# A change to a kernel

A Trainium2 kernel in Tile. Each change is traced through the code before it is run; then its result is given, and at the end why.

## The inputs

From the reference program:

~~~python
D_MODEL = 1024
BATCH = 1
SEQ = 256
DEPTH = 2
CHUNK = 64
Q_BLOCK = 128
RMS_EPS = 1e-6
D_FF = 2816
POOL_WINDOWS = (2, 4, 8, 16)
POOL_GROUP = D_MODEL // 8
POOL_WIDTH = POOL_GROUP * len(POOL_WINDOWS)
FOX_HEADS = 8
FOX_HEAD_DIM = D_MODEL // (2 * FOX_HEADS)
FOX_WIDTH = FOX_HEADS * FOX_HEAD_DIM
AB_IN = POOL_WIDTH + 3 * FOX_WIDTH + FOX_HEADS
AB_MIX = POOL_WIDTH + FOX_WIDTH
MLA_HEADS = 16
MLA_NOPE = 64
MLA_ROPE = 32
MLA_V = 64
MLA_Q_LORA = 256
MLA_KV_LORA = 128
MLA_IN = MLA_Q_LORA + MLA_KV_LORA + MLA_ROPE
ROPE_THETA = 10000.0
N_EVEN = (DEPTH + 1) // 2
N_ODD = DEPTH // 2
N_A_LAYERS = DEPTH // 2
N_B_LAYERS = DEPTH - N_A_LAYERS
EPS = 1e-6
NEG = -1e30
M_HEADS = 8
M_DV = D_MODEL // M_HEADS
M_DQK = M_DV // 2
M_CHUNK = 64
N_QH = 16
N_KVH = 4
HEAD_DIM = 64
CMP_BLOCK = 32
CMP_STRIDE = 16
CMP_HIDDEN = 256
SEL_BLOCK = 64
SEL_TOPK = 16
WINDOW = 512
Q_BLOCK_2 = 64
FORCE_SCORE = 1e4
_drawn_inputs = setup_inputs
def setup_inputs(seed=0):
    out = dict(first_inputs(seed))
    for name, value in second_inputs(seed + 1).items():
        if name != "x":
            out[name + "_2"] = value
    return out
def setup_inputs(seed=0):
    import zlib
    import numpy as np
    out = dict(_drawn_inputs(seed))
    spreads = {}
    factors = {'mla_q_norm': 6.131,
     'mla_kv_norm': 4.02,
     'ffn_norm_2': 3.245,
     'a_g_head_2': 5.45,
     'kv_norm_2': 8.0,
     'cmp_pe_2': 8.0,
     'k_norm_2': 8.0,
     'b_q_norm_2': 8.0}
    for name, (base, spread) in spreads.items():
        noise = np.random.default_rng([zlib.crc32(name.encode()), seed]).standard_normal(out[name].shape)
        drawn = base * np.exp(spread * noise) if base else spread * noise
        out[name] = __import__('jax').numpy.asarray(drawn.astype(out[name].dtype))
    for name, factor in factors.items():
        out[name] = (out[name] * factor).astype(out[name].dtype)
    return out
~~~

## The kernel

This version passes the check below. Parts that the changes do not touch are left out, as marked.

~~~python
from contextlib import ExitStack
import numpy as np
import concourse.bass as bass
import concourse.tile as tile
from concourse import mybir
from concourse._compat import with_exitstack
F32 = mybir.dt.float32
F32R = mybir.dt.float32r
BF = mybir.dt.bfloat16
I32 = mybir.dt.int32
AF = mybir.ActivationFunctionType
ALU = mybir.AluOpType
AX = mybir.AxisListType
PSUM = bass.MemoryType.PSUM
P = 128
T = 256
D = 1024
DFF = 2816
UNIT = 1024
NRAW = 4
NSPL = 8
EPS = 1e-6
NEG = -1e30
# ... lines 24 to 30 stand in the diff
def _constants():
    c = np.zeros((P, C_N), np.float32)
    p = np.arange(P)
    c[:, C_ID:C_ID + P] = np.eye(P)
    c[:, C_TRI:C_TRI + P] = p[:, None] <= p[None, :]
    c[:, C_ONE:C_ONE + P] = 1.0
    c[:, C_MC:C_MC + P] = np.where(p[None, :] > p[:, None], NEG, 0.0)
    c[:, C_MT:C_MT + P] = np.where(p[:, None] > p[None, :], NEG, 0.0)
    c[:, C_MM:C_MM + P] = np.where(p[None, :] // 64 > p[:, None] // 64, NEG, 0.0)
    for t in range(2):
        j = np.arange(16)
        ok = (j[None, :] < 15) & (16 * j[None, :] + 31 <= t * P + p[:, None])
        c[:, C_CMP + 16 * t:C_CMP + 16 * t + 16] = np.where(ok, 0.0, NEG)
    for h in range(8):
        c[[h, 32 + h, 64 + h], C_SEL + h] = 1.0
    c[:, C_V31] = p >= 31
    frq = (10000.0 ** (-np.arange(0, 32, 2) / 32)).astype(np.float32)
# ... lines 48 to 53 stand in the diff
        self.hi, self.lo, self.k0, self.n = hi, lo, k0, n
    def at(self, k, a, b):
        o = (k - self.k0) * self.n
        return self.hi[:, o + a:o + b], self.lo[:, o + a:o + b]
class K:
    def __init__(self, tc, ctx):
        self.tc, self.nc, self.ctx = tc, tc.nc, ctx
        e = ctx.enter_context
        self.cst = e(tc.tile_pool(name="cst", bufs=1))
        self.raw = e(tc.tile_pool(name="raw", bufs=NRAW))
        self.spl = e(tc.tile_pool(name="spl", bufs=NSPL))
        self.xt = e(tc.tile_pool(name="xt", bufs=2))
        self.tmp = e(tc.tile_pool(name="tmp", bufs=2))
        self.mm = e(tc.tile_pool(name="mm", bufs=6, space=PSUM))
        self.tr = e(tc.tile_pool(name="tr", bufs=2, space=PSUM))
        self.plan, self.made = [], []
        self.used = self.freed = 0
    def mat(self, w, c0, c1, k0, k1):
        n = c1 - c0
        if (k1 - k0) * n > UNIT:
            for k in range(k0, k1, UNIT // n):
                self.mat(w, c0, c1, k, k + UNIT // n)
            return
        src = w[k0 * P:k1 * P, c0:c1].rearrange("(c p) n -> p c n", p=P)
        self.plan.append(((k1 - k0) * n, k0, n, [(lambda r: r.rearrange("p (c n) -> p c n", n=n), src)], None))
    def pump(self, n=NSPL):
        nc = self.nc
        while len(self.made) < len(self.plan) and len(self.made) < self.freed + n:
            size, k0, n, srcs, cuts = self.plan[len(self.made)]
            raw = self.raw.tile([P, UNIT], F32, name="raw")
            for view, ap in srcs:
                nc.sync.dma_start(view(raw[:, :size]), ap)
            hi = self.spl.tile([P, UNIT], F32R, name="whi")
            lo = self.spl.tile([P, UNIT], F32R, name="wlo")
            for dst, src in cuts or [(lambda a: a, lambda a: a)]:
                h, l, r = dst(hi[:, :size]), dst(lo[:, :size]), src(raw[:, :size])
                nc.scalar.copy(h, r)
                nc.vector.tensor_sub(l, r, h.bitcast(F32))
            self.made.append(Unit(hi, lo, k0, n))
    def take(self):
        self.pump()
        self.used += 1
        return self.made[self.used - 1]
    def free(self, n=None):
        self.freed = self.used if n is None else self.freed + n
        self.pump()
    def mm3(self, out, x, w, start, stop):
        mm = self.nc.tensor.matmul
        (xh, xl), (wh, wl) = x, w
        mm(out, xh, wh, start=start, stop=False)
        mm(out, xh, wl, start=False, stop=False)
        mm(out, xl, wh, start=False, stop=stop)
    def ws3(self, out, w, x, start, stop):
        mm = self.nc.tensor.matmul
        (xh, xl), (wh, wl) = x, w
        mm(out, wh, xh, start=start, stop=False)
        mm(out, wh, xl, start=False, stop=False)
        mm(out, wl, xh, start=False, stop=stop)
    def pair(self):
        return self.xt.tile([P, 8, T], F32R, name="xh"), self.xt.tile([P, 8, T], F32R, name="xl")
    def bank(self):
        return self.mm.tile([P, 512], F32, name="bank")
    def tbank(self):
        return self.tr.tile([P, 512], F32, name="tbank")
    def rsqrt(self, out, x, n, scale=1.0, eps=0.0, v=None):
        shape = [P, *n] if isinstance(n, tuple) else [P, n]
        u, a, y = (self.tmp.tile(shape, F32, name=f"rs{c}{'x'.join(map(str, shape[1:]))}") for c in "uay")
        v = v or self.nc.gpsimd
        v.tensor_scalar(u, x, 0.5 * scale, 0.5 * eps, op0=ALU.mult, op1=ALU.add)
        v.tensor_scalar(y.bitcast(I32), u.bitcast(I32), -0.5, float(0x5ef759df - 2 ** 31), op0=ALU.mult, op1=ALU.add)
        for it in range(3):
            o = y if it < 2 else out
            if n == 1:
                v.tensor_scalar(a, y, y, u, op0=ALU.mult, op1=ALU.mult)
                v.tensor_scalar(o, a, -1.5, y, op0=ALU.add, op1=ALU.mult)
                continue
            v.tensor_mul(a, y, y)
            v.tensor_mul(a, a, u)
            v.tensor_scalar(a, a, -1.5, None, op0=ALU.add)
            v.tensor_mul(o, a, y)
    def split(self, hi, lo, src):
        self.nc.scalar.copy(hi, src)
        self.nc.vector.tensor_sub(lo, src, hi.bitcast(F32))
    def rms(self, rs, src, n, gain=None):
        nc = self.nc
        junk = self.tmp.tile([P, D], BF, name="junk", bufs=1)
        nc.scalar.activation(junk[:, :n], src, AF.Square, accum_out=rs)
        self.rsqrt(rs, rs, 1, 1.0 / n, EPS)
# ... lines 142 to 145 left out
    def turn(self, t, q):
        nc = self.nc
        xh, xl, _, gain, _ = self.nx
        o = slice(t * P, (t + 1) * P)
        c = slice(q * 4, q * 4 + 4)
        with self.first_up():
            ps = self.tbank().rearrange("p (c n) -> p c n", c=4)
            for i in range(4):
                nc.tensor.transpose(ps[:, i, :], self.H[:, t, (q * 4 + i) * P:(q * 4 + i + 1) * P], self.ident)
            xg = self.tmp.tile([P, 4, P], F32, name="xg")
            nc.vector.tensor_mul(xg, ps, gain[:, c].unsqueeze(2).to_broadcast([P, 4, P]))
            self.split(xh[:, c, o], xl[:, c, o], xg)
    def lead(self, rs=None):
# ... lines 159 to 161 left out
        xh, xl = self.pair()
        self.known = rs is not None
        if rs is None:
            rs = self.tmp.tile([P, 2], F32, name="rs")
        self.nx = (xh, xl, rs, *self.gains.pop(0))
    def scales(self, t):
        _, _, rs, _, final = self.nx
# ... lines 169 to 179 left out
        r1 = pool.tile([P, 2], F32, name="r1", bufs=2)
        self.rms(r1[:, 0:1], h, D)
        junk = self.tmp.tile([P, D], BF, name="junk", bufs=1)
        nc.scalar.activation(junk, g, AF.Square, scale=r1[:, 0:1], accum_out=r1[:, 1:2])
        self.rsqrt(r, r1[:, 1:2], 1, 1.0 / D, EPS)
        nc.vector.tensor_mul(r, r, r1[:, 0:1])
        nc.scalar.mul(h, g, r1[:, 0:1])
    def first(self, us, dots, then=None):
        n = len(us) // 4
        with self.in_order():
            for i, u in enumerate(us):
                dots(u, 0)
                if i in (n - 1, 2 * n - 1):
                    self.turn(1, (i + 1) // n - 1)
            self.scales(1)
            for i, u in enumerate(us):
                dots(u, 1)
                self.free(1)
                if then and i == n:
                    then()
    def tail(self, us, dots, add, then={}):
        self.lead()
        with self.in_order():
# ... lines 203 to 207 left out
            with self.first_up():
                for n in range(2):
                    add(0, n)
# ... lines 211 to 213 left out
            for i, u in enumerate(us[:k]):
                for n in range(2):
                    dots(u, 1, n)
                if i < 2 and self.nx:
                    self.turn(0, i)
                self.free(1)
            if self.nx:
                self.scales(0)
            for n in range(2):
                for u in us[k:]:
                    dots(u, 1, n)
                with self.first_up():
                    add(1, n)
                if not self.nx:
                    self.store(1, n)
        self.free()
# ... lines 230 to 232 left out
    def rows(self, cols, out=None):
        nc = self.nc
        ps = self.tbank()[:, :T]
# ... lines 236 to 250 left out
    def ffn(self, hooks=None, then=None):
        nc = self.nc
        xh, xl, rs = self.nx[:3]
        tk = [slice(0, P), slice(P, T)]
        with ExitStack() as ctx:
# ... lines 256 to 262 left out
            def act(j, t, g, u, w):
                s = self.tmp.tile([P, 512], F32, name="sil")
                nc.scalar.activation(s[:, :w], g, AF.Silu, scale=rs[:, t:t + 1])
                nc.vector.scalar_tensor_tensor(s[:, :w], u, rs[:, t:t + 1], s[:, :w], op0=ALU.mult, op1=ALU.mult)
                def turn():
                    n = w // P
                    pt = self.tbank().rearrange("p (c n) -> p c n", c=4)
                    for c in range(n):
                        nc.tensor.transpose(pt[:, c, :], s[:, c * P:(c + 1) * P], self.ident)
                    self.split(hh[:, j * 4:j * 4 + n, tk[t]], hl[:, j * 4:j * 4 + n, tk[t]], pt[:, :n, :])
# ... lines 273 to 311 left out
            def add(t, n):
# ... lines 313 to 326 left out
        for _ in self.mixer(yh, yl, then):
            pass
    def mixer(self, yh, yl, then={}):
# ... lines 330 to 344 left out
        def add(t, n):
# ... lines 346 to 359 left out
        r = self.tmp.tile([P, 512], F32, name="sil")[:8].rearrange("p (a t) -> p a t", a=2)
# ... lines 361 to 370 left out
        ps = self.tbank()
# ... lines 372 to 375 left out
    def attention(self, pool, heads, q, k, v, yh, yl, y0, mask, extra=None, scale=None, fill=None):
        nc = self.nc
        mm = nc.tensor.matmul
        pairs = heads // 2
        S = {}
# ... lines 381 to 416 left out
        def turn(p):
            e0, e1 = S[p]
            S[p] = []
            for j in range(2):
                pt = self.tbank()[:, :384]
                nc.tensor.transpose(pt[:, 0:P], e0[:, j], self.ident)
                nc.tensor.transpose(pt[:, P:T], e1[:, j, :P], self.ident)
                nc.tensor.transpose(pt[:, T:384], e1[:, j, P:], self.ident)
                et = pool.tile([P, 384], F32, name="et", bufs=3)
                (nc.vector.tensor_copy if j else nc.scalar.copy)(et, pt)
                S[p].append(et)
        def values(p):
            po = self.bank()[:, :T]
            for j in range(2):
                h = 2 * p + j
                et = S[p][j]
# ... lines 433 to 445 left out
        self.drain(self.mixer(yh, yl), pairs, turn, values, True)
    def drain(self, out, pairs, turn, values, order=False):
# ... lines 448 to 457 left out
        for _ in out:
# ... lines 459 to 469 left out
    def cols3(self, xh, xl, n, us=None, c0=0, free=True):
# ... lines 471 to 479 left out
    def col(self, xh, xl):
        u = self.take()
        ps = self.bank()[:, :T]
        for k in range(8):
            self.ws3(ps, u.at(k, 0, P), (xh[:, k, :], xl[:, k, :]), k == 0, k == 7)
        self.free()
        return ps
    def fox(self, bias):
        nc = self.nc
        xh, xl, rs = self.nx[:3]
        with ExitStack() as ctx:
# ... lines 491 to 508 left out
            qT = pool.tile([P, 4, T], F32, name="qT")
# ... lines 510 to 514 left out
            sums = pool.tile([P, 2, 16 + T], F32, name="sums")
# ... lines 516 to 531 left out
                df = self.tmp.tile([P, 512], F32, name="sil")[:, :T]
# ... lines 533 to 550 left out
                    y = self.tmp.tile([P, 512], F32, name="sil")[:, :T]
# ... lines 552 to 574 left out
    def rope_tables(self, positions):
# ... lines 576 to 579 left out
        with self.tc.tile_pool(name="rope", bufs=1) as pool:
# ... lines 581 to 605 left out
        sw = self.tmp.tile([P, 512], F32, name="sil")[:, :T]
# ... lines 607 to 610 left out
    def mla(self):
        nc = self.nc
        xh, xl, rs = self.nx[:3]
        with ExitStack() as ctx:
# ... lines 615 to 622 left out
            rq = pool.tile([P, 2], F32, name="rq")
# ... lines 624 to 630 left out
            def latent_kv(t):
# ... lines 632 to 636 left out
                def turn():
                    pt = self.tbank()[:, :P]
                    nc.tensor.transpose(ptr[:32, o], cn[:, t, 384:], self.ident)
                    nc.tensor.transpose(pt, cn[:, t, 256:384], self.ident)
                    nc.scalar.mul(ch[:, 2, o], pt, gc[:, 2:3])
                    nc.vector.scalar_tensor_tensor(cl[:, 2, o], pt, gc[:, 2:3], ch[:, 2, o].bitcast(F32), op0=ALU.mult,
                                                   op1=ALU.subtract)
                return turn
            def latent_q(t):
                o = slice(t * P, (t + 1) * P)
                nc.vector.tensor_copy(cn[:, t, :256], pq[t])
                def turn():
                    pt = self.tbank()[:, :T].rearrange("p (c n) -> p c n", c=2)
                    for c in range(2):
                        nc.tensor.transpose(pt[:, c, :], cn[:, t, c * P:(c + 1) * P], self.ident)
                    for c in range(2):
                        nc.scalar.mul(ch[:, c, o], pt[:, c], gc[:, c:c + 1])
                        nc.vector.scalar_tensor_tensor(cl[:, c, o], pt[:, c], gc[:, c:c + 1], ch[:, c, o].bitcast(F32),
                                                       op0=ALU.mult, op1=ALU.subtract)
# ... lines 656 to 689 left out
            qT = pool.tile([96, 16, T], F32, name="qT")
            kT = pool.tile([96, 16, T], F32, name="kT")
            v = pool.tile([P, 2, 1024], F32, name="v")
            def queries(i):
                us = [self.take(), self.take()]
                def dots(a):
                    ps = self.bank()[:, :T]
                    for z, u in enumerate(us):
                        self.ws3(ps, u.at(z, a, a + P), (ch[:, z, :], cl[:, z, :]), z == 0, z == 1)
                    return ps
                for c in range(2):
                    ps = dots(512 + c * P)
                    qr = self.tmp.tile([P, 512], F32, name="sil")[:, :T]
                    sw = self.rope(qr, ps, P)
                    for j in range(4):
                        o = slice(32 * j, 32 * j + 32)
                        (nc.gpsimd if j > 1 else nc.vector).tensor_add(qT[64:96, 8 * i + 4 * c + j, :], qr[o], sw[o])
                    for z in range(2):
                        ps = dots((2 * c + z) * P)
                        h = 8 * i + 4 * c + 2 * z
                        nc.scalar.copy(qT[:64, h, :], ps[:64])
                        (nc.vector.tensor_copy if z else nc.scalar.copy)(qT[:64, h + 1, :], ps[64:])
                if i:
                    self.free()
# ... lines 714 to 752 left out
    def dots2(self, xh, xl, ps, u, t, n0, n1):
        for k in range(u.k0, min(u.k0 + UNIT // u.n, 8)):
            self.mm3(ps, (xh[:, k, t * P:(t + 1) * P], xl[:, k, t * P:(t + 1) * P]), u.at(k, n0, n1), k == 0, k == 7)
    def tok3(self, xh, xl, ps, us, n0, n1):
        for t in range(2):
            for u in us:
                self.dots2(xh, xl, ps[t], u, t, n0, n1)
    def mlstm(self, bias):
        nc = self.nc
        mm = nc.tensor.matmul
        xh, xl, rs = self.nx[:3]
        with ExitStack() as ctx:
# ... lines 765 to 771 left out
            def gate(t, c, ps):
                o = sg[:, t, c:c + ps.shape[-1]]
                nc.scalar.activation(o, ps, AF.Tanh, scale=hs[:, t:t + 1])
                nc.gpsimd.tensor_scalar(o, o, 0.5, 0.5, op0=ALU.mult, op1=ALU.add)
# ... lines 776 to 783 left out
            def decay():
# ... lines 785 to 794 left out
                pa = self.tbank()
# ... lines 796 to 836 left out
            S = {}
# ... lines 838 to 858 left out
            def finish(pn, h0, n):
                r = pool.tile([P, 4, 2, 3], F32, name="hr", bufs=2)[:, :, :, :n]
                num = [x.rearrange("p (h d) -> p h d", d=129)[:, :n, :128] for x in pn]
                for t in range(2):
# ... lines 863 to 865 left out
                    sq = pool.tile([P, 3, P], F32, name="sq", bufs=2)
# ... lines 867 to 879 left out
            def turn(h0, n):
                c = slice(h0, h0 + n)
                for t in range(2):
                    o = slice(t * P, (t + 1) * P)
                    ps = self.tbank().rearrange("p (c n) -> p c n", c=4)[:, :n]
                    for i in range(n):
                        nc.tensor.transpose(ps[:, i, :], y[:, t, (h0 + i) * P:(h0 + i + 1) * P], self.ident)
                    xg = self.tmp.tile([P, 4, P], F32, name="xg")[:, :n]
                    nc.vector.tensor_mul(xg, ps, gh[:, c].unsqueeze(2).to_broadcast([P, n, P]))
                    self.split(yh[:, c, o], yl[:, c, o], xg)
# ... lines 890 to 892 left out
            for h in range(8):
                if h in (0, 3):
                    ps = [self.bank()[:, :264] for _ in range(2)]
                if h < 6:
                    self.tok3(xh, xl, ps, [self.take()], 0, 264)
                    self.free()
                    weigh(h + 2)
                if h in (2, 5):
                    for t in range(2):
                        gate(t, 496 if h == 2 else 760, ps[t])
                g = h // 3
                h0, n = groups[g]
                if h == 6:
                    turn(*groups[0])
                if h == h0:
                    pn = [self.bank()[:, :387] for _ in range(2)]
                apply(h, pn, h - h0)
                if h == h0 + n - 1:
                    finish(pn, h0, n)
            self.mix_out(yh, yl, {2: lambda: turn(*groups[1]), 5: lambda: turn(*groups[2])})
    def plan_kv(self, w):
        for c in (0, 512, 1024):
            self.mat(w, c, c + 512, 0, 8)
    def kv(self, ctx, w2):
        nc = self.nc
        per = self.ctx.enter_context(self.tc.tile_pool(name="per", bufs=1))
        self.kT = per.tile([P, 2, 2, T], F32, name="kTs")
        self.vv = per.tile([P, 2, 2, T], F32, name="vvs")
        self.kc = per.tile([P, 4, 32], F32, name="kcs")
        self.vc = per.tile([P, 4, 64], F32, name="vcs")
        self.kq = per.tile([P, 3], F32, name="kq")
        nc.vector.tensor_scalar(self.kq, self.g[:, G_KN:G_KN + 3], self.g[:, G_QN:G_QN + 1], 0.125, op0=ALU.mult, op1=ALU.mult)
        nc.gpsimd.memset(self.kc, 0.0)
        cp = self.cp = ctx.enter_context(self.tc.tile_pool(name="cmp", bufs=1))
# ... lines 927 to 931 left out
        xh, xl, rs = self.nx[:3]
        def spread(t, cx):
            pt = self.tbank().rearrange("p (c n) -> p c n", c=4)
            for c in range(4):
                nc.tensor.transpose(pt[:, c, :], cx[:, c * P:(c + 1) * P], self.ident)
            for j in range(2):
                src = pt[64 * j:64 * j + 64]
                copy = nc.scalar.copy if j else nc.vector.tensor_copy
                copy(tk4[:64, :, j, t * P:(t + 1) * P], src)
                if t:
                    copy(tk4[64:, :, j, P - 1:T - 1], src)
                else:
                    copy(tk4[64:, :, j, :P - 1], src[:, :, 1:])
        def branch(b, ps):
            kn = self.tmp.tile([P, 512], F32, name="sil").rearrange("p (t h d) -> p t h d", t=2, d=64)
            sq = self.tmp.tile([P, 4, P], F32, name="xg").rearrange("p a (z d) -> p (a z) d", d=64)
            r = self.tmp.tile([P, 8], F32, name="hrr8")
            for t in range(2):
                nc.scalar.activation(sq[:, 4 * t:4 * t + 4], ps[t][:, :T].rearrange("p (h d) -> p h d", d=64), AF.Square,
                                     scale=rs[:, t:t + 1])
            nc.vector.tensor_reduce(r, sq, axis=AX.X, op=ALU.add)
            self.rsqrt(r, r, 8, 1.0 / 64, EPS)
            for t in range(2):
                q = r[:, 4 * t:4 * t + 4]
                nc.gpsimd.tensor_scalar(q, q, rs[:, t:t + 1], None, op0=ALU.mult)
                nc.vector.tensor_mul(kn[:, t], ps[t][:, :T].rearrange("p (h d) -> p h d", d=64),
                                     q.unsqueeze(2).to_broadcast([P, 4, 64]))
                nc.scalar.mul(self.vv[:, t, b, :], ps[t][:, T:], rs[:, t:t + 1])
            def turn():
                pt = self.tbank().rearrange("p (c n) -> p c n", c=2)
                for t in range(2):
                    for c in range(2):
                        nc.tensor.transpose(pt[:, c, t * P:(t + 1) * P], kn[:, t, 2 * c:2 * c + 2].rearrange("p h d -> p (h d)"),
                                            self.ident)
                nc.vector.tensor_scalar(self.kT[:, :, b, :], pt, self.kq[:, 1 + b:2 + b], None, op0=ALU.mult)
            return turn
        with ExitStack() as inner:
            pool = inner.enter_context(self.tc.tile_pool(name="kv", bufs=1))
            ps = [self.bank(), self.bank()]
            self.first([self.take() for _ in range(4)], lambda u, t: self.dots2(xh, xl, ps[t], u, t, 0, 512))
            cx = pool.tile([P, 2, 512], F32, name="cx")
            for t in range(2):
                nc.scalar.mul(cx[:, t, :], ps[t], rs[:, t:t + 1])
            turns = []
            for b in range(2):
                ps = [self.bank(), self.bank()]
                for i in range(4):
                    self.tok3(xh, xl, ps, [self.take()], 0, 512)
                    self.free()
# ... lines 981 to 984 left out
                    if b == 0 and i == 3:
                        self.turn(0, 0)
                    if b == 1 and i == 0:
                        self.turn(0, 1)
                if b:
                    turns.pop()()
                turns.append(branch(b, ps))
        return turns[0]
    def plan_cmp(self, w1):
        self.mat(w1, 0, 256, 0, 16)
    def cmp_build(self, b):
# ... lines 996 to 1000 left out
        for i in range(2):
            src = self.tk[:, b, :, 16 * i:16 * i + 240].rearrange("p h (c j s) -> p j h c s", j=8, s=2)[..., 0]
            pe = self.pe[:, b * 16 + 8 * i:b * 16 + 8 * i + 8]
            ex = self.tmp.tile([P, 512], F32, name="sil").rearrange("p (j h c) -> p j h c", h=4, c=16)[:, :, :, :15]
            nc.vector.tensor_add(ex, src, pe.unsqueeze(2).unsqueeze(3).to_broadcast([P, 8, 4, 15]))
            self.split(*[e[:, 8 * i:8 * i + 8, :, :15] for e in self.ex], ex)
    def cmp_prod(self, b, late):
        nc = self.nc
        ps = self.bank()[:, :T]
        for q in range(4):
            u = self.take()
            for j in range(q * 4, q * 4 + 4):
                self.mm3(ps, [e[:, j].rearrange("p h c -> p (h c)") for e in self.ex], u.at(j, 0, T), j == 0, j == 15)
            self.free()
        hid = self.cp.tile([P, T], F32, name="hid")
        nc.scalar.activation(hid, ps, AF.Silu)
        late.append(lambda: self.cmp_turn(b, hid, late))
    def cmp_turn(self, b, hid, late):
        nc = self.nc
        pt = self.tbank()[:, :T].rearrange("p (c n) -> p c n", c=2)
        for c in range(2):
            nc.tensor.transpose(pt[:, c, :], hid[:, c * P:(c + 1) * P], self.ident)
        if b == 0:
            ht = self.cp.tile([P, 2, P], F32, name="ht")
            nc.scalar.copy(ht, pt)
            pk = self.tbank()[:, :64]
# ... lines 1027 to 1029 left out
            self.head_norm(kn, pk.unsqueeze(1), None, 1)
            def keys():
                kt = self.tbank()[:64, :P]
                nc.tensor.transpose(kt, kn[:, 0, :], self.ident)
                kv4 = kt.rearrange("p (h c) -> p h c", c=32)[:, :, :15]
                nc.vector.tensor_scalar(self.kc[:64, :, :15], kv4, self.kq[:64, 0:1], None, op0=ALU.mult)
                nc.vector.tensor_scalar(self.kc[64:, :, 16:31], kv4, self.kq[:64, 0:1], None, op0=ALU.mult)
            late.append(keys)
            return
        hr = self.tk.rearrange("p a h n -> p (a h n)")[:, :1024].rearrange("p (c h n) -> p c h n", c=2, h=4)
        for c in range(2):
            nc.vector.tensor_copy(
                hr[:, c].rearrange("p h (g s) -> p h g s", g=4),
                pt[:, c, :].rearrange("p (h s) -> p h s", h=4).unsqueeze(2).to_broadcast([P, 4, 4, 32]))
        def values():
            pk = self.tbank()[:, :T].rearrange("p (h d) -> p h d", d=64)
            for h in range(4):
                for c in range(2):
                    nc.tensor.matmul(pk[:, h, :], hr[:, c, h, :], self.w2s[:, 1, c, :], start=c == 0, stop=c == 1,
                                     skip_group_check=True)
            nc.scalar.copy(self.vc, pk)
        late.append(values)
    def head_norm(self, out, ps, rs, n):
        nc = self.nc
        sq = self.tmp.tile([P, 4, P], F32, name="xg").rearrange("p a b -> p (a b)")[:, :n * 64]
        sq = sq.rearrange("p (h d) -> p h d", d=64)
        r = self.tmp.tile([P, n], F32, name=f"hrr{n}")
        nc.scalar.activation(sq, ps, AF.Square, scale=1.0 if rs is None else rs)
        nc.vector.tensor_reduce(r, sq, axis=AX.X, op=ALU.add)
        self.rsqrt(r, r, n, 1.0 / 64, EPS)
        if rs is not None:
            nc.vector.tensor_scalar(r, r, rs, None, op0=ALU.mult)
# ... lines 1062 to 1068 stand in the diff
        mm = nc.tensor.matmul
        xh, xl, rs = self.nx[:3]
        with ExitStack() as ctx:
            pool = ctx.enter_context(self.tc.tile_pool(name="nsa", bufs=1))
            kz = pool.tile([P, 4, 2, 2, T], F32, name="kz")
            nc.gpsimd.memset(kz[64:, :, 0], 0.0)
            nc.gpsimd.memset(kz[:64, :, 1], 0.0)
            for h in range(4):
                o = slice(64 * (h % 2), 64 * (h % 2) + 64)
                for j in range(2):
                    (nc.scalar.copy if j else nc.vector.tensor_copy)(kz[64 * j:64 * j + 64, h, j], self.kT[o, h // 2])
            vz = pool.tile([P, 4, 2, P], F32, name="vz")
            nc.gpsimd.memset(vz, 0.0)
            for g in range(4):
                o = slice(32 * g, 32 * g + 32)
                nc.vector.tensor_copy(vz[o, :, g // 2, 64 * (g % 2):64 * (g % 2) + 64], self.vc[o])
# ... lines 1085 to 1156 stand in the diff
            S = {}
            def logits(p):
                h = p // 2
                p0 = self.bank().rearrange("p (j b s) -> p j b s", j=2, b=2)
                p1 = [self.bank().rearrange("p (b s) -> p b s", b=2) for _ in range(2)]
                for j in range(2):
                    mm(p0[:, j], qT[:, p, :P], kz[:, h, j, :, :P], start=j == 0, stop=False, skip_group_check=True)
                    mm(p1[j], qT[:, p, P:], kz[:, h, j], start=True, stop=False, skip_group_check=True)
                    mm(p1[j][:, :, P:], self.identb, m2, start=False, stop=True, skip_group_check=True)
                mm(p0.rearrange("p j b s -> p (j b) s"), self.identb, m4, start=False, stop=True, skip_group_check=True)
                S[p] = [p0, *p1]
            def soft(p):
                st = pool.tile([P, 3, 3, 4], F32, name="st", bufs=2)
                es = []
                for i, x in enumerate(S[p]):
                    n = P if i == 0 else T
                    m = 4 if i == 0 else 2
                    x3 = x.rearrange("p j b s -> p (j b) s") if i == 0 else x
                    nm = st[:, 0, i, :m]
                    nc.vector.tensor_reduce(nm, x3, axis=AX.X, op=ALU.max, negate=True)
                    if i == 0:
                        nm2 = nm.rearrange("p (j b) -> p j b", b=2)
                        nc.vector.tensor_mul(nm2, nm2, rq[:, 0, 2 * p:2 * p + 2].unsqueeze(2).to_broadcast([P, 2, 2]))
                    else:
                        nc.vector.tensor_scalar(nm, nm, rq[:, 1, 2 * p + i - 1:2 * p + i], None, op0=ALU.mult)
                    e = pool.tile([P, m, n], F32, name=f"e{i}", bufs=2)
                    for b in range(m):
                        h = 2 * p + (b // 2 if i == 0 else i - 1)
                        nc.scalar.activation(e[:, b], x3[:, b], AF.Exp, bias=st[:, 0, i, b:b + 1],
                                             scale=rq[:, min(i, 1), h:h + 1],
                                             accum_out=st[:, 1, i, b:b + 1])
                    nc.vector.reciprocal(st[:, 2, i, :m], st[:, 1, i, :m])
                    g = gt[:, min(i, 1), 16:].rearrange("p (b h) -> p h b", b=2)
                    g = g[:, 2 * p:2 * p + 2, :] if i == 0 else g[:, 2 * p + i - 1, :]
                    s = st[:, 2, i, :m].rearrange("p (j b) -> p j b", b=2) if i == 0 else st[:, 2, i, :m]
                    nc.vector.tensor_mul(s, s, g)
                    nc.gpsimd.tensor_mul(e, e, st[:, 2, i, :m].unsqueeze(2).to_broadcast([P, m, n]))
                    es.append(e)
                S[p] = es
            def turn(p):
                e0, *e1 = S[p]
                S[p] = []
                for j in range(2):
                    et = pool.tile([P, 2, 384], F32, name="et", bufs=3)
                    for b in range(2):
                        pt = self.tbank()[:, :384]
                        nc.tensor.transpose(pt[:, :P], e0[:, 2 * j + b], self.ident)
                        nc.tensor.transpose(pt[:, P:T], e1[j][:, b, :P], self.ident)
                        nc.tensor.transpose(pt[:, T:], e1[j][:, b, P:], self.ident)
                        (nc.scalar.copy if b else nc.vector.tensor_copy)(et[:, b], pt)
                    S[p].append(et)
# ... lines 1208 to 1227 stand in the diff
@with_exitstack
def kernel_body(
    ctx, tc, cst, x, positions, norm_ffn, norm_mix, norm_final, ffn_w_gate, ffn_w_up, ffn_w_down, ab_w_in,
    ab_b_forget, pool_w, pool_scale, ab_w_out, mla_w_in, mla_q_norm, mla_kv_norm, mla_w_q_b,
    mla_w_kv_b, mla_w_out, ffn_norm_2, ffn_w_in_2, ffn_w_out_2, mix_norm_2, a_w_in_2, a_b_if_2,
    a_g_head_2, a_w_out_2, kv_norm_2, kv_w_2, cmp_pe_2, cmp_w1_2, cmp_w2_2, k_norm_2, b_w_in_2,
    b_q_norm_2, b_w_out_2, out, stop=99,
):
    nc = tc.nc
    k = K(tc, ctx)
    k.out = out.rearrange("b (t p) d -> p (b t) d", p=P)
    k.H = k.cst.tile([P, 2, D], F32, name="H")
    k.c = k.cst.tile([P, C_N], F32, name="c")
    k.ident = k.c[:, C_ID:C_ID + P]
    rows = k.cst.tile([P, 2, P], F32, name="rows")
    gcols = k.cst.tile([P, 2, P], F32, name="gcols")
    xv = x.rearrange("b (t p) d -> p (b t) d", p=P)
# ... lines 1245 to 1247 left out
    ps = k.tbank()[:, :8]
    nc.tensor.transpose(ps, rows[:8, 1, :], k.ident[:8, :8])
# ... lines 1250 to 1256 left out
    for q in range(2):
        k.turn(0, q)
    k.scales(0)
    k.pump()
    def row(at, ap, n, i=0):
        nc.sync.dma_start(rows[at:at + n, i, :], ap)
    def late():
# ... lines 1264 to 1279 left out
        nc.sync.dma_start(bf, ab_b_forget.to_broadcast([P, 8]))
        nc.sync.dma_start(bif, a_b_if_2.rearrange("l a h -> l (a h)").to_broadcast([P, 16]))
    def later(_):
        for i in range(2):
            ps = k.tbank()[:, :P]
            nc.tensor.transpose(ps, rows[:, i, :], k.ident)
# ... lines 1286 to 1292 left out
        nc.vector.tensor_copy(k.sel, k.c[:, C_SEL:C_SEL + 8].unsqueeze(2).to_broadcast([P, 8, P]))
# ... lines 1294 to 1297 left out
    def cast(at, n, name):
        t = k.cst.tile([P, n], BF, name=name)
        nc.vector.tensor_copy(t, k.c[:, at:at + n])
# ... lines 1301 to 1323 left out
    def gains(at, n):
        return [(k.g[:, at + 8 * i:at + 8 * i + 8], False) for i in range(n)]
# ... lines 1326 to 1330 left out
    def open_fin():
        pool = fin.enter_context(tc.tile_pool(name="fin", bufs=1))
        w = pool.tile([P, D], F32, name="w")
        nc.scalar.dma_start(w, norm_final.unsqueeze(0).to_broadcast([P, D]))
        k.final = (pool, w)
    rest = []
    steps = [
        lambda: k.ffn({1: later}),
# ... lines 1339 to 1346 left out
        lambda: rest.append(k.kv(cmp, cmp_w2_2)),
        lambda: (k.ffn({0: lambda l: k.cmp_build(0), 1: lambda l: k.cmp_prod(0, l), 2: lambda l: k.cmp_build(1),
                        3: lambda l: k.cmp_prod(1, l)}, rest.pop()), cmp.close()),
# ... lines 1350 to 1360 left out
def kernel(**inputs):
# ... lines 1362 to 1367 left out
    args = [nc.dram_tensor(n, a.shape, mybir.dt.from_np(a.dtype), kind="ExternalInput").ap() for n, a in arrays.items()]
# ... lines 1369 to 1373 left out
~~~

## The check

Each version is built for the chip and then run in the instruction-level simulator with its race detector on. The run must end, and the outputs must be finite and agree with the reference within bounds. A version can fail by a data race, a semaphore race, a deadlock, NaN or inf, wrong values, a read of memory that it has not written, or a refusal by the build. The simulator fills memory that was never written with NaN and refuses most reads of bytes that still belong to an earlier tile. Tile gives a tile its slot at its first write; tiles of one tag take their slots in the order in which the code first writes them, while other ready work may be reordered; a deadlock over slots is found when the kernel is built.

## Change 1, to the kernel above

~~~diff
--- before.py
+++ after.py
@@ -24,7 +24,8 @@
 HIGH = 100
 C_ID, C_TRI, C_ONE, C_MC, C_MT, C_MM, C_CMP, C_SEL, C_V31, C_FRQ, C_SGN, C_CNT = (
     0, 128, 256, 384, 512, 640, 768, 800, 808, 809, 810, 811)
-C_N = 827
+C_BLK = 827
+C_N = 829
 G_FFN, G_MIX, G_FFN2, G_MIX2, G_KV, G_MQ, G_MKV, G_PS, G_HEAD, G_KN, G_QN = (
     0, 32, 48, 80, 96, 104, 106, 107, 111, 119, 122)
 G_N = 123
@@ -48,6 +49,8 @@
     c[:, C_FRQ] = frq[p % 16]
     c[:, C_SGN] = np.where(p % 32 < 16, -1.0, 1.0)
     c[:, C_CNT:C_CNT + 16] = np.arange(1, 17)
+    c[:64, C_BLK] = 1.0
+    c[64:, C_BLK + 1] = 1.0
     return c
 class Unit:
     def __init__(self, hi, lo, k0, n):
@@ -1062,7 +1065,9 @@
         nc.vector.tensor_mul(out, ps, r.unsqueeze(2).to_broadcast([P, n, 64]))
     def plan_nsa(self, w, wo):
         self.mat(w, 0, 512, 0, 8)
-        self.mat(w, 512, 1072, 0, 8)
+        self.mat(w, 1024, 1072, 0, 8)
+        for c in range(512, 1024, P):
+            self.mat(w, c, c + P, 0, 8)
         self.plan_out(wo)
     def nsa(self):
         nc = self.nc
@@ -1085,72 +1090,92 @@
             qT = pool.tile([P, 8, T], F32, name="qT")
             gt = pool.tile([P, 2, 48], F32, name="gt")
             rq = pool.tile([P, 2, 16], F32, name="rq")
-            def evac(parts, t, h0):
+            r2 = pool.tile([P, 2], F32, name="r2")
+            pct = pool.tile([P, 4, T], F32, name="pct")
+            def norms(h, n):
+                r = rq[:, :, h:h + n]
+                for t in range(2):
+                    nc.gpsimd.tensor_scalar(r[:, t], r[:, t], r2[:, t:t + 1], None, op0=ALU.mult)
+                self.rsqrt(r, r, (2, n), 1.0 / 64, EPS)
+                for t in range(2):
+                    nc.gpsimd.tensor_scalar(r[:, t], r[:, t], rs[:, t:t + 1], None, op0=ALU.mult)
+            ps = [self.bank(), self.bank()]
+            self.first([self.take() for _ in range(4)], lambda u, t: self.dots2(xh, xl, ps[t], u, t, 0, 512))
+            nc.gpsimd.tensor_mul(r2, rs, rs)
+            raws = []
+            for t in range(2):
                 raw = self.tmp.tile([P, 512], F32, name="sil")
                 sq = self.tmp.tile([P, 4, P], F32, name="xg").rearrange("p a b -> p (a b)")
-                o = 0
-                for ps in parts:
-                    n = ps.shape[-1]
-                    nc.scalar.copy(raw[:, o:o + n], ps)
-                    nc.scalar.activation(sq[:, o:o + n], ps, AF.Square, scale=rs[:, t:t + 1])
-                    o += n
-                nc.vector.tensor_reduce(rq[:, t, h0:h0 + 8], sq.rearrange("p (h d) -> p h d", d=64), axis=AX.X, op=ALU.add)
-                return raw
-            def turn(raw, t, c0):
-                pt = self.tbank().rearrange("p (c n) -> p c n", c=4)
+                nc.scalar.copy(raw, ps[t])
+                nc.scalar.activation(sq, ps[t], AF.Square)
+                nc.vector.tensor_reduce(rq[:, t, :8], sq.rearrange("p (h d) -> p h d", d=64), axis=AX.X, op=ALU.add)
+                raws.append(raw)
+            norms(0, 8)
+            def gates():
+                u = self.take()
+                ps = self.bank()[:48, :T]
+                for k in range(8):
+                    self.ws3(ps, u.at(k, 0, 48), (xh[:, k, :], xl[:, k, :]), k == 0, k == 7)
+                self.free()
+                gT = pool.tile([48, T], F32, name="gT")
+                nc.scalar.copy(gT, ps)
+                def turn():
+                    pt = self.tbank()[:, :96].rearrange("p (t n) -> p t n", t=2)
+                    for t in range(2):
+                        nc.tensor.transpose(pt[:, t], gT[:, t * P:(t + 1) * P], self.ident[:48, :48])
+                    nc.vector.tensor_mul(gt, pt, rs.unsqueeze(2).to_broadcast([P, 2, 48]))
+                    gf = gt.rearrange("p t h -> p (t h)")
+                    nc.scalar.activation(gf, gf, AF.Exp, scale=-1.0)
+                    nc.gpsimd.tensor_scalar(gf, gf, 1.0, None, op0=ALU.add)
+                    nc.vector.reciprocal(gf, gf)
+                    nc.gpsimd.tensor_scalar(gt[:, 0, :16], gt[:, 0, :16], self.c[:, C_V31:C_V31 + 1], None, op0=ALU.mult)
+                return turn
+            def queries(c):
+                ps = self.col(xh, xl)
+                nc.vector.tensor_copy(qT[:, c], ps)
+                sq = self.tmp.tile([P, 4, P], F32, name="xg").rearrange("p a b -> p (a b)")[:, :T]
+                nc.scalar.activation(sq, ps, AF.Square)
+                def sums():
+                    ss = self.tbank()[:, :4].rearrange("p (t n) -> p t n", t=2)
+                    for t in range(2):
+                        mm(ss[:, t], sq[:, t * P:(t + 1) * P], self.c[:, C_BLK:C_BLK + 2], start=True, stop=True,
+                           skip_group_check=True)
+                    nc.vector.tensor_copy(rq[:, :, 2 * c:2 * c + 2], ss)
+                return sums
+            def compressed(h0, t):
+                ps = self.tbank()[:, :P]
                 for c in range(4):
-                    nc.tensor.transpose(pt[:, c, :], raw[:, c * P:(c + 1) * P], self.ident)
-                nc.vector.tensor_copy(qT[:, c0:c0 + 4, t * P:(t + 1) * P], pt)
-            ps = [self.bank(), self.bank()]
-            self.first([self.take() for _ in range(4)], lambda u, t: self.dots2(xh, xl, ps[t], u, t, 0, 512))
-            raws = [evac([ps[t]], t, 0) for t in range(2)]
-            pa = [self.bank()[:, :256] for _ in range(2)]
-            pb = [self.bank()[:, :304] for _ in range(2)]
-            for i in range(8):
-                u = self.take()
-                self.tok3(xh, xl, pa, [u], 0, 256)
-                self.tok3(xh, xl, pb, [u], 256, 560)
-                self.free()
-                if i == 4:
-                    for t in range(2):
-                        turn(raws[t], t, 0)
-            raws = [evac([pa[t], pb[t][:, :256]], t, 8) for t in range(2)]
-            for t in range(2):
-                nc.scalar.mul(gt[:, t, :], pb[t][:, 256:304], rs[:, t:t + 1])
-                turn(raws[t], t, 4)
-            rqf = rq.rearrange("p t h -> p (t h)")
-            self.rsqrt(rqf, rqf, 32, 1.0 / 64, EPS)
-            for t in range(2):
-                nc.vector.tensor_scalar(rq[:, t], rq[:, t], rs[:, t:t + 1], None, op0=ALU.mult)
-            gf = gt.rearrange("p t h -> p (t h)")
-            nc.scalar.activation(gf, gf, AF.Exp, scale=-1.0)
-            nc.vector.tensor_scalar(gf, gf, 1.0, None, op0=ALU.add)
-            nc.vector.reciprocal(gf, gf)
-            nc.vector.tensor_scalar(gt[:, 0, :16], gt[:, 0, :16], self.c[:, C_V31:C_V31 + 1], None, op0=ALU.mult)
-            pct = pool.tile([P, 4, T], F32, name="pct")
-            for t in range(2):
-                ps = self.bank()[:, :T]
-                for c in range(8):
-                    mm(ps[:, c * 32:c * 32 + 32], qT[:, c, t * P:(t + 1) * P], self.kc[:, c // 2, :], start=True, stop=True,
-                       skip_group_check=True)
-                pc = self.tmp.tile([P, 512], F32, name="sil").rearrange("p (h c) -> p h c", c=32)
+                    mm(ps[:, c * 32:c * 32 + 32], qT[:, h0 // 2 + c, t * P:(t + 1) * P], self.kc[:, h0 // 4 + c // 2, :],
+                       start=True, stop=True, skip_group_check=True)
+                pc = self.tmp.tile([P, 512], F32, name="sil")[:, :T].rearrange("p (h c) -> p h c", c=32)
                 nc.gpsimd.memset(pc, 0.0)
                 p3 = pc[:, :, :16]
                 nc.vector.tensor_mul(p3, ps.rearrange("p (h c) -> p h c", c=16),
-                                     rq[:, t].unsqueeze(2).to_broadcast([P, 16, 16]))
-                nc.vector.tensor_add(p3, p3, self.c[:, C_CMP + 16 * t:C_CMP + 16 * t + 16].unsqueeze(1).to_broadcast([P, 16, 16]))
-                mx = pool.tile([P, 16], F32, name="mx", bufs=2)
+                                     rq[:, t, h0:h0 + 8].unsqueeze(2).to_broadcast([P, 8, 16]))
+                nc.vector.tensor_add(p3, p3, self.c[:, C_CMP + 16 * t:C_CMP + 16 * t + 16].unsqueeze(1).to_broadcast([P, 8, 16]))
+                mx = pool.tile([P, 8], F32, name="mx", bufs=2)
                 nc.vector.tensor_reduce(mx, p3, axis=AX.X, op=ALU.max)
-                nc.vector.tensor_sub(p3, p3, mx.unsqueeze(2).to_broadcast([P, 16, 16]))
+                nc.vector.tensor_sub(p3, p3, mx.unsqueeze(2).to_broadcast([P, 8, 16]))
                 nc.scalar.activation(p3, p3, AF.Exp)
                 nc.vector.tensor_reduce(mx, p3, axis=AX.X, op=ALU.add)
                 nc.vector.reciprocal(mx, mx)
-                nc.vector.tensor_mul(mx, mx, gt[:, t, :16])
-                nc.vector.tensor_mul(p3, p3, mx.unsqueeze(2).to_broadcast([P, 16, 16]))
-                pt = self.tbank().rearrange("p (h n) -> p h n", h=4)
-                for h in range(4):
-                    nc.tensor.transpose(pt[:, h, :], pc[:, 4 * h:4 * h + 4, :].rearrange("p g c -> p (g c)"), self.ident)
-                nc.scalar.copy(pct[:, :, t * P:(t + 1) * P], pt)
+                nc.vector.tensor_mul(mx, mx, gt[:, t, h0:h0 + 8])
+                nc.vector.tensor_mul(p3, p3, mx.unsqueeze(2).to_broadcast([P, 8, 16]))
+                def turn():
+                    pt = self.tbank()[:, :T].rearrange("p (h n) -> p h n", h=2)
+                    for h in range(2):
+                        nc.tensor.transpose(pt[:, h, :], pc[:, 4 * h:4 * h + 4, :].rearrange("p g c -> p (g c)"), self.ident)
+                    nc.scalar.copy(pct[:, h0 // 4:h0 // 4 + 2, t * P:(t + 1) * P], pt)
+                return turn
+            gate = gates()
+            for t in range(2):
+                pt = self.tbank().rearrange("p (c n) -> p c n", c=4)
+                for c in range(4):
+                    nc.tensor.transpose(pt[:, c, :], raws[t][:, c * P:(c + 1) * P], self.ident)
+                (nc.scalar.copy if t else nc.vector.tensor_copy)(qT[:, :4, t * P:(t + 1) * P], pt)
+            sums = [queries(4)]
+            gate()
+            later = [compressed(0, t) for t in range(2)]
             yh, yl = self.pair()
             m4 = self.mcb.unsqueeze(1).to_broadcast([P, 4, P])
             m2 = self.mcb.unsqueeze(1).to_broadcast([P, 2, P])
@@ -1208,20 +1233,33 @@
             def values(p):
                 h = p // 2
                 po = self.bank()[:, :T]
-                mm(po, vz[:, h, p % 2, :], pct[:, h, :], start=True, stop=False, skip_group_check=True)
                 for j in range(2):
                     o = po[64 * j:64 * j + 64]
                     for b in range(2):
                         et = S[p][j][:, b]
-                        mm(o, self.vv[:, 0, b, h * 64:h * 64 + 64], et[:, :T], start=False, stop=False, skip_group_check=True)
-                        mm(o[:, P:], self.vv[:, 1, b, h * 64:h * 64 + 64], et[:, T:], start=False, stop=b == 1,
+                        mm(o, self.vv[:, 0, b, h * 64:h * 64 + 64], et[:, :T], start=b == 0, stop=False, skip_group_check=True)
+                        mm(o[:, P:], self.vv[:, 1, b, h * 64:h * 64 + 64], et[:, T:], start=False, stop=False,
                            skip_group_check=True)
+                mm(po, vz[:, h, p % 2, :], pct[:, h, :], start=False, stop=True, skip_group_check=True)
                 self.split(yh[:, p, :], yl[:, p, :], po)
             for s in range(8):
                 logits(s)
                 if s > 1:
                     values(s - 2)
                 soft(s)
+                if s < 3:
+                    sums.append(queries(5 + s))
+                if s < 4:
+                    sums.pop(0)()
+                if s == 3:
+                    norms(8, 8)
+                if s < 2:
+                    later.pop(0)()
+                if s == 4:
+                    later = [compressed(8, t) for t in range(2)]
+                if s == 5:
+                    for turned in later:
+                        turned()
                 if s:
                     turn(s - 1)
             self.drain(self.mixer(yh, yl), 8, turn, values)
~~~

### Trace

1. The hunks, in order.
 - `C_BLK = 827`, `C_N = 829`: two more columns in the constant array and in `k.c`.
 - `_constants`: column 827 is 1 on rows 0-63, column 828 is 1 on rows 64-127.
 - `plan_nsa`: after columns 0-512 come 1024-1072, then four blocks of 128 from 512; `plan` order changes.
 - `nsa` front: new `r2`, `gT`, and helpers `norms`, `gates`, `queries`, `compressed`; tags `sil`, `xg`, `bank`, `tbank`, `mx`, `rs*2x8`; tiles `qT`, `rq`, `pct` gain partial writes.
 - `values`: the `pct` matmul moves from first to last, and the start flags change.
 - Loop over `s`: `queries`, `sums`, `norms`, `compressed` and their turns are interleaved.

2. Constants. Is column 827 free? `C_CNT` is 811 and fills 811-826, so 827 and 828 are new, and `np.zeros((P, C_N))` covers them. The load of `k.c` is in left-out lines; `k.c` itself is shaped by `C_N`. Nothing printed shows a fixed end of 827.

3. Weight units. `mat(w, 0, 512, 0, 8)` is 4096 wide, split by 1024//512 = 2 into four units: four takes in `first`. `mat(w, 1024, 1072, 0, 8)` is 8·48 = 384 ≤ 1024, one unit with n = 48; `u.at(k, 0, 48)` gives columns 48k to 48k+48, last 336-384, inside `size`. Each 128 block is exactly 1024, one unit; `col` reads `u.at(k, 0, P)`, last 896-1024. Takes run 4, then `gates`, then `queries(4)`, then 5, 6, 7 at s = 0, 1, 2. That equals plan order, and `plan_out` units follow in the mixer. After `first`, `freed` is advanced by four `free(1)` calls, and `gates` and `col` each call `self.free()`, while the condition in `pump` keeps `made` at most 8 past `freed`. The order holds.

4. Gates. `ws3` yields `ps[48, 256]`, stationary 48 columns, moving 256, over `xh` for both token halves; `first` has run `turn(1, ·)` by then. `gT` is fully written by `nc.scalar.copy(gT, ps)`. The transposes take `[48,128]` with a 48×48 identity into `pt[:, t]` of `[128,48]`. The product with `rs` then matches the old `nc.scalar.mul(gt[:, t, :], pb[t][:, 256:304], rs)`, whose columns were 512+256+256 = 1024 onward. Exp(-x), +1 and reciprocal remain, now partly on GpSimd, all in SBUF. The gate values match.

5. Norms, first half. Old: Square with scale `rs`, sum, rsqrt, times `rs`. New: the unscaled sum times `r2 = rs*rs`, then the same. `rq[:, :, 0:8]` is written for both t by the reduces before `norms(0, 8)`. `rsqrt` with `(2, n)` makes `[P,2,8]` tiles, and the tuple fails `n == 1`, taking the elementwise branch. `out` aliases `x`, but `x` is only read in the first line. GpSimd operands are all SBUF, which it may access (it cannot touch PSUM).

6. `queries(c)`, c = 4..7. `col` gives 128 columns by 256 tokens, the same orientation as the transposed `raw`, so `qT[:, c]` is right. `sums` multiplies `sq[:, t-half]` as lhsT (K = 128 columns, M = 128 tokens) by `C_BLK:C_BLK+2`: column 0 sums the even head, column 1 the odd. Result `[128,2]` goes to heads 2c, 2c+1 of `rq`; c = 4 gives 8, 9 and c = 7 gives 14, 15. Does the second `start=True` in the bank spoil the first? The Trainium skill's PSUM page states it clears bits, not data; nothing accumulates here, so `ss` survives.

7. Does `xg`, with two slots, deadlock? `sums` starts as [4]. s=0: append 5, pop 4. s=1: `queries(6)` needs the slot of 4, whose reader was issued at s=0. s=2: `queries(7)` needs the slot of 5, read at s=1; then 6 is popped. s=3: 7 is popped. Each reuse follows the last reader in code order. The two `sq` of the first half end at their reduce. No cycle.

8. `sil`, two slots. Both `raws` live until the transposes into `qT[:, :4]`; `norms`, `gates` and `queries` take no `sil`. Then `compressed(0, 0)` and `(0, 1)` take both, read at s=0 and s=1. At s=4 `compressed(8, ·)` takes both, read at s=5. The `sil` of the next `ffn` comes after. This closes as well.

9. PSUM slots. Each iteration takes three `bank` tiles for logits, drained by `soft(s)` in the same iteration, one for `values` drained by `split`, one for `queries` drained by copy and Square; six slots suffice in code order. Every `tbank` is evacuated right after its matmuls. VectorE and ScalarE both read the `queries` bank; Tile orders two engines on one bank within a tensor.

10. `compressed` shapes. h0=0: `qT` chunks 0-3, `kc` 0,0,1,1; h0=8: chunks 4-7, `kc` 2,2,3,3; the old rule was c//2. Output 4·32 = 128 columns = 8 heads of 16. `pc` is 256 columns as 8×32, memset whole, so columns 16-31 are zero when transposed. Two transposes of 128 columns fill `pct[:, h0//4:h0//4+2]`. `rq` heads 8-15 are finished by `norms(8, 8)` at s=3, before `compressed(8, ·)` at s=4 and `soft(4)`.

11. Is `pct` written before `values` reads it? `values(0)` at s=2 reads `pct[:, 0]`, both halves written at s=0 and 1. `values(3)` at s=5 reads index 1, written. `values(4)` at s=6 reads index 2, written at s=5. `logits(5..7)` read `qT` chunks written at s=0..2. Names: the inner `turn` and `sums` are local to their helpers, so the outer `turn(p)` and list `sums` are not clobbered.

12. `values` flags. For j=0, b=0, `start` covers partitions 0-63 by 256 columns; the `P:` product then adds, b=1 adds. For j=1, `start` covers 64-127. Does it wipe j=0's bits? The PSUM page gives the zero region as the bank times the quadrants written, so quadrants 2-3 only. The last matmul over all 128 partitions has `start=False` where every bit is set, so it adds everywhere. The sum equals the old one.

13. Space: `gT` adds 1 KiB, `r2` and the small rsqrt tiles little, against the dropped 32-wide ones; the total cannot be formed from printed lines.

14. Weighing: no fault emerged. The riskiest new access is the closing `mm(po, vz..., start=False, stop=True)` over two separately started halves, closed by the per-quadrant clearing. Next is the `xg` rotation, closed by the pop at each step. The unseen load of `k.c` and the space total leave a little doubt. The forecast is that the run ends with agreeing values.

Verdict before the run: it passes the check (chance of passing: 88 in 100).

### Result

The version passed the check.

## Why change 1 passed

A near version read memory that it had not written, or went out of bounds:

~~~text
RuntimeError: Attempt to read data for sbuf tensor pct_14540 (id: 2448) accessed memory that's potentially conflicting with
  - hh_12872 (line 260, id: 2168)
~~~

From that version to this one:

~~~diff
--- before.py
+++ after.py
@@ -1256,10 +1256,9 @@
                 if s < 2:
                     later.pop(0)()
-                elif s < 4:
-                    pass
-                elif s < 6:
-                    later.append(compressed(8, s - 4))
-                else:
-                    later.pop(0)()
+                if s == 4:
+                    later = [compressed(8, t) for t in range(2)]
+                if s == 5:
+                    for turned in later:
+                        turned()
                 if s:
                     turn(s - 1)
~~~

The tightest place is the second half of `pct`. In iteration `s`, `values(s - 2)` is issued before the block that handles `later`, and `values(p)` reads `pct[:, h, :]` with `h = p // 2`, across both token halves. So `values(4)`, issued at s=6, is the first reader of `pct[:, 2]`. Its writers are the two `turn` closures of `compressed(8, t)`, each copying into `pct[:, 2:4]` for one token half. Here both are built at s=4, and `for turned in later: turned()` runs both at s=5, one iteration ahead of the reader.

The near version built them at s=4 and s=5 and ran `later.pop(0)()` only at s=6 and s=7. Index 2 had then no writer in code order when `values(4)` came, so those bytes still counted as the earlier tile's. The message fits: a read of `pct_14540` conflicting with `hh_12872`. It does not name the reading instruction; `values(4)` is likely.

The rule comes from the code's order and the stated check: a read must follow, in code order, the writes of its own bytes. A first write to other parts of the tile, at s=0 and s=1, does not cover index 2. The first half is safe: both closures run at s=0 and s=1, before `values(0)` at s=2.

The trace in hindsight. The forecast was right. Step 11 decided it: "`values(4)` at s=6 reads index 2, written at s=5", which is exactly the distance the near version lost. Step 10 supplies the other half, since `norms(8, 8)` at s=3 precedes `compressed(8, ·)` at s=4.



Step 14 ranked the closing `start=False` matmul as riskiest, while the near run failed on the `pct` order. The pass settles for the simulator the doubts over the unseen load of `k.c` and the space total, which rested on left-out lines or could not be summed. The `start` flags also gave right values there; for the chip they rest on the Trainium skill's PSUM page, which clears bits per bank and written quadrants.

To carry over. When the producer of a tile is split into deferred closures inside a pipelined loop, list for each slice the iteration that writes it and the first that reads it, counting the order of calls within one iteration.
